# A change to a kernel

A Trainium2 kernel in Tile. Each change is traced through the code before it is run; then its result is given, and at the end why.

## The inputs

From the reference program:

~~~python
D_MODEL = 1024
BATCH = 1
SEQ = 1024
DEPTH = 1
GRID_W = 64
HEAD_DIM = 64
D_MIX = D_MODEL
A_HEADS = 8
A_KV_HEADS = 2
B_HEADS = 8
A_WIDTH = A_HEADS * HEAD_DIM
A_KV_WIDTH = A_KV_HEADS * HEAD_DIM
B_WIDTH = B_HEADS * HEAD_DIM
SPLITS = (A_WIDTH, A_KV_WIDTH, A_KV_WIDTH, A_WIDTH, B_WIDTH, B_WIDTH, B_WIDTH, B_WIDTH)
D_IN = sum(SPLITS)
Q_BLOCK = 128
AXIS_DIM = HEAD_DIM // 2
ROPE_PAIRS = AXIS_DIM // 2
ROPE_THETA = 10000.0
NA_KH = 8
NA_KW = 16
NA_COL_BLOCK = 16
NA_BAND = NA_COL_BLOCK + NA_KW
EPS = 1e-6
kernel_name = "hymba_gqa_axialrope_natten_encoder"
_drawn_inputs = setup_inputs
def setup_inputs(seed: int = 0) -> dict:
    key = jax.random.key(seed)
    ks = jax.random.split(key, 9)
    x = jax.random.normal(ks[0], (BATCH, SEQ, D_MODEL), jnp.float32)
    norm_gain = 1.0 + 0.02 * jax.random.normal(ks[1], (DEPTH, D_MODEL), jnp.float32)
    w_in = jax.random.normal(ks[2], (DEPTH, D_MODEL, D_IN), jnp.float32) * D_MODEL ** -0.5
    q_norm_a = 1.0 + 0.02 * jax.random.normal(ks[3], (DEPTH, HEAD_DIM), jnp.float32)
    k_norm_a = 1.0 + 0.02 * jax.random.normal(ks[4], (DEPTH, HEAD_DIM), jnp.float32)
    na_rpb = 0.02 * jax.random.normal(ks[5], (DEPTH, B_HEADS, 2 * NA_KH - 1, 2 * NA_KW - 1), jnp.float32)
    w_out = jax.random.normal(ks[6], (DEPTH, D_MIX, D_MODEL), jnp.float32) * D_MIX ** -0.5
    final_norm_gain = 1.0 + 0.02 * jax.random.normal(ks[7], (D_MODEL,), jnp.float32)
    return {"x": x, "norm_gain": norm_gain, "w_in": w_in, "q_norm_a": q_norm_a,
            "k_norm_a": k_norm_a, "na_rpb": na_rpb, "w_out": w_out,
            "final_norm_gain": final_norm_gain}
def setup_inputs(seed=0):
    import zlib
    import numpy as np
    out = dict(_drawn_inputs(seed))
    spreads = {}
    factors = {'norm_gain': 8.0,
     'q_norm_a': 8.0,
     'k_norm_a': 8.0,
     'na_rpb': 34.614,
     'final_norm_gain': 8.194}
    for name, (base, spread) in spreads.items():
        noise = np.random.default_rng([zlib.crc32(name.encode()), seed]).standard_normal(out[name].shape)
        drawn = base * np.exp(spread * noise) if base else spread * noise
        out[name] = __import__('jax').numpy.asarray(drawn.astype(out[name].dtype))
    for name, factor in factors.items():
        out[name] = (out[name] * factor).astype(out[name].dtype)
    return out
~~~

## The kernel

This version passes the check below. Parts that the changes do not touch are left out, as marked.

~~~python
from contextlib import ExitStack
import numpy as np
import concourse.bass as bass
import concourse.tile as tile
from concourse import mybir
from concourse._compat import with_exitstack
F32 = mybir.dt.float32
F16 = mybir.dt.float16
BF16 = mybir.dt.bfloat16
AF = mybir.ActivationFunctionType
OP = mybir.AluOpType
AX = mybir.AxisListType
PSUM = bass.MemoryType.PSUM
P = 128
KC = 8
NU = 8
GC = 256
NH = 8
D = 64
NX = 4
ALO = 960
SKEW_A, SKEW_B = 4, 5
FILL_A = [(4, 4.2), (7, 3.4)]
FILL_A_END = 3
FILL_B = [(12, 3.4), (24, 3), (2, 2.5)]
FILL_B_END = 3
SPLIT_AT = (39, 55, 56)
SPLIT_DELAY = (1, 2, 1, 3)
NEG = -1.0e38
EPS = 1e-6
LN_P = 14.0 * float(np.log(2.0))
AREA = 34816
SLOTS = {"both": (16384, 2048, 4), "qc": (24576, 2048, 2), "stg1": (28672, 2048, 3), "stg": (16384, 2048, 4),
         "t": (0, 1536, 5), "ptb": (7680, 1536, 5), "ob": (15360, 1024, 1), "th": (22528, 10240, 2), "y": (22528, 2048, 1),
         "p32": (AREA + 14336, 1536, 2)}
BIAS = {(0, 0): ("ar", 16384), (0, 1): ("rq", 8192), (1, 0): 0, (1, 1): 1}
KVA, QA, QB, KB, VB, GA, GB = 0, 1, 3, 5, 7, 11, 9
ROW0 = [min(max(r - 4, 0), 8) for r in range(16)]
class Flow:
    def __init__(self):
        self.slot = 0
        self.due = {}
        self.queue = []
        self.credit = 0.0
    def at(self, delay, pos, fn, *a):
        self.due.setdefault((self.slot + delay, pos), []).append((fn, a))
    def run(self, pos):
        for fn, a in self.due.pop((self.slot, pos), []):
            fn(*a)
    def add(self, *gens):
        self.queue += gens
    def fill(self, n):
        self.credit += n
        while self.credit >= 1.0 and self.queue:
            try:
                next(self.queue[0])
                self.credit -= 1.0
            except StopIteration:
                self.queue.pop(0)
        if not self.queue:
            self.credit = 0.0
    def step(self, n, first=None, second=None, last=None):
        self.run("pre")
        if first:
            first()
        self.run("mid")
        if second:
            second()
        self.run("post")
        self.fill(n)
        if last:
            last()
        self.run("end")
        self.slot += 1
@with_exitstack
def kernel_body(ctx: ExitStack, tc: tile.TileContext, x: bass.AP, w: bass.AP, wo: bass.AP,
# ... lines 77 to 79 left out
    act, dve, pool, pe, sp = nc.scalar, nc.vector, nc.gpsimd, nc.tensor, nc.sync
    one = ctx.enter_context(tc.tile_pool(name="one", bufs=1))
    wraw = ctx.enter_context(tc.tile_pool(name="wraw", bufs=2))
    whl = ctx.enter_context(tc.tile_pool(name="whl", bufs=2))
    tiny = ctx.enter_context(tc.tile_pool(name="tiny", bufs=8))
    ps_s = ctx.enter_context(tc.tile_pool(name="ps_s", bufs=2, space=PSUM))
    ps_v = ctx.enter_context(tc.tile_pool(name="ps_v", bufs=2, space=PSUM))
    ps_p = ctx.enter_context(tc.tile_pool(name="ps_p", bufs=2, space=PSUM))
    ctx.enter_context(tc.manual_schedule(engines={pe.engine}))
    fl = Flow()
    at = fl.at
    def dap(t, off, ap):
        return bass.AP(tensor=t.tensor, offset=t.offset + off, ap=ap)
    def rows_of(t, u, width, off, n):
        return dap(t, 8 * u * width + off, [[64 * width, 16], [width, 8], [1, n]])
    ar = one.tile([P, 17, 512], F32, name="ar").rearrange("p a b -> p (a b)")
    rq = one.tile([P, 9, 512], F32, name="rq").rearrange("p a b -> p (a b)")
    def carve(store, off, shape, dt):
        n = 4 if dt == F32 else 2
        t = store[:, off // 4:off // 4 + int(np.prod(shape)) * n // 4]
        t = t if n == 4 else t.bitcast(dt)
        if len(shape) == 1:
            return t
        names = "abcdef"[:len(shape)]
        return t.rearrange(f"p ({' '.join(names)}) -> p {' '.join(names)}", **dict(zip(names, shape)))
    def area(off, shape, dt):
        return carve(ar, off, shape, dt)
    turn = {}
    def slot(kind, shape, dt):
        off, size, n = SLOTS[kind]
        k = turn[kind] = turn.get(kind, -1) + 1
        off += k % n * size
        return area(off, shape[1:], dt) if off < AREA else carve(rq, off - AREA, shape[1:], dt)
    def w4(i, shape, dt, name):
        if i >= 4:
            return area((i - 4) * 4096, shape[1:], dt)
        return one.tile(shape, dt, tag=f"w{i}", name=name)
    def r6(i, shape, dt, name):
        if i >= 2:
            return carve(rq, (i - 2) * 6144, shape[1:], dt)
        return one.tile(shape, dt, tag=f"r{i}", name=name)
    def tn(name, n=1, tag="t"):
        return tiny.tile([P, n], F32, tag=tag, name=name)
    raw, wp, late, x2 = {}, {}, {}, {}
    def load_w(g):
        if g == 15:
            t = x2["a"] = wraw.tile([P, 2, 1024], F32, tag="raw", name="x2a")
            for u in range(2):
                x2[u] = t[:, u]
                load_x2(u)
            return
        raw[g] = wraw.tile([P, KC, GC], F32, tag="raw", name=f"raw{g}")
        if g in gate:
            pool.tensor_copy(raw[g][:, 0, :1], xr[gate[g]][:, 1:])
        pool.dma_start(raw[g], w[g] if g < 13 else wo[g - 13])
    xts, gate = [], {}
    ident = one.tile([P, NH, 1024], F16, tag="khh", name="ident").bitcast(F32).rearrange("p a b -> p (a b)")[:, :P]
    ones = area(0, [P], F32)[:1]
    grow = one.tile([P, 1024], F32, tag="gain", name="gain_i")[:1]
    gain = ps_s.tile([P, 1024], F32, tag="s", name="gain_p")
    dve.memset(ones, 1.0)
    mh = one.tile([P, NU], F32, name="mh")
    pool.memset(mh, -0.5)
    qkg = one.tile([P, 4, D], F32, name="qkg")
    def load_x(u):
        xts.append(w4(u % NX, [P, 1024], F32, f"x{u}"))
        (act if u == 0 else sp).dma_start(xts[u], rows_of(x, u, 1024, 0, 1024))
    sp.dma_start(grow, dap(gain_in, 0, [[1024, 1], [1, 1024]]))
    load_x(0)
    sp.dma_start(ident, colmask[:, 384:])
    for c in range(2):
        cs = slice(c * 512, (c + 1) * 512)
        pe.matmul(gain[:, cs], ones, grow[:, cs], start=True, stop=True)
    raw[0] = wraw.tile([P, KC, GC], F32, tag="raw", name="raw0")
    for i in range(2):
        sp.dma_start(raw[0][:, 4 * i:4 * i + 4], w[0, :, 4 * i:4 * i + 4])
    load_x(1)
    raw[1] = wraw.tile([P, KC, GC], F32, tag="raw", name="raw1")
    def load_w1(*cs):
        for i in cs:
            sp.dma_start(raw[1][:, 2 * i:2 * i + 2], w[1, :, 2 * i:2 * i + 2])
    load_w1(*range(2))
    sm = one.tile([P, 96], F32, name="sm")
    S_, RC, EC = 0, 17, 34
    GX, GXI, GQ, GK, SCA = 51, 52, 53, 54, 55
    SCB, NSB, FB, VF = 56, 58, 60, 62
    G2 = 70
    def col(i, n=1):
        return sm[:, i:i + n]
    def scale_gain():
        dve.tensor_reduce(out=col(GXI), in_=gain, axis=AX.X, op=OP.max, apply_absolute_value=True)
        dve.tensor_scalar(col(GXI), col(GXI), 1e-30, 2.0 ** -10, op0=OP.max, op1=OP.mult)
        dve.reciprocal(col(GX), col(GXI))
    tabs = one.tile([P, 4, NU, D], F32, tag="klo", name="tabs")
    def tables_in():
        sp.dma_start(qkg, dap(qk_gain, 0, [[0, P], [D, 4], [1, D]]))
        for k in range(2):
            sp.dma_start(tabs[:, k], rope[k])
    def tables():
        for k, dst in ((0, GQ), (2, GK)):
            dve.tensor_reduce(out=col(dst), in_=qkg[:, k, :], axis=AX.X, op=OP.max, apply_absolute_value=True)
            dve.tensor_scalar(col(dst), col(dst), 1e-30, 2.0 ** -12, op0=OP.max, op1=OP.mult)
        dve.tensor_tensor(col(SCA), col(GQ), col(GK), op=OP.mult)
        dve.tensor_scalar(col(SCA), col(SCA), 0.125, None, op0=OP.mult)
        for dst in (GQ, GK):
            dve.reciprocal(col(dst), col(dst))
        for k in range(4):
            dve.tensor_scalar(qkg[:, k, :], qkg[:, k, :], col(GQ if k < 2 else GK), None, op0=OP.mult)
    def scale_tab(k):
        pool.tensor_tensor(tabs[:, k], tabs[:, k % 2], qkg[:, k:k + 1, :].to_broadcast([P, NU, D]), op=OP.mult)
    hT = [one.tile([P, KC, 1024], F16, tag=f"hT{i}", name=f"hT{i}") for i in range(2)]
    xhl, xr = {}, {}
    def x_sq(u, e):
        xhl[u] = one.tile([P, 1024], BF16, tag=f"m{u % 4}", name=f"xsq{u}")
        xr[u] = tn(f"xs{u}", 2, "xs")
        junk = xhl[u]
        if e is act:
            act.activation(junk, xts[u], AF.Square, accum_out=xr[u][:, :1])
        else:
            dve.tensor_tensor_reduce(out=junk, in0=xts[u], in1=xts[u], scale=1.0, scalar=0.0, op0=OP.mult,
                                     op1=OP.add, accum_out=xr[u][:, :1])
    def x_rs(u):
        t = xr[u]
        dve.tensor_scalar(t[:, :1], t[:, :1], 1.0 / 1024, EPS, op0=OP.mult, op1=OP.add)
        pool.tensor_tensor(t[:, 1:], t[:, :1], mh[:, :1], op=OP.pow)
        pool.tensor_tensor(t[:, 1:], t[:, 1:], col(GX), op=OP.mult)
    def x_y(u):
        dve.scalar_tensor_tensor(xts[u], xts[u], xr[u][:, 1:], gain, op0=OP.mult, op1=OP.mult)
    xps = [ps_s.tile([P, 1024], F32, tag="s", name="xT"), [ps_v.tile([P, 512], F32, tag="pv", name=f"xT{i}") for i in range(2)]]
    def x_halves(u):
        t = xps[u % 2]
        for i, a in enumerate(t if u % 2 else [t]):
            n = a.shape[1] // P
            yield a.rearrange("p (k t) -> p k t", t=P), [h[:, i * n:(i + 1) * n, u * P:(u + 1) * P] for h in hT]
    def x_t(u):
        k = 0
        for a, _ in x_halves(u):
            for i in range(a.shape[1]):
                pe.transpose(a[:, i], xts[u][:, k * P:(k + 1) * P], ident)
                k += 1
    def x_hi(u):
        for a, h in x_halves(u):
            act.activation(h[0], a, AF.Copy)
    def x_lo(u):
        for a, h in x_halves(u):
            dve.tensor_tensor(h[1], a, h[0], op=OP.subtract)
    ahead = []
    def proj_tile(name):
        return ahead.pop(0) if ahead else ps_p.tile([P, 2, GC], F32, tag="pj", name=name)
    wss = {}
    def prep_a(g):
        if g < 15:
            t = whl.tile([P, 2, KC, GC], F16, tag="whl", name=f"whl{g}")
        else:
            if g == 15:
                late["w"] = one.tile([P, 2, 2, KC, GC], F16, tag="hT0", name="whl15")
            t = late["w"][:, g - 15]
        wp[g] = (t[:, 0], t[:, 1])
        wss[g] = tn(f"wss{g}", 1, "ws")
        if g:
            act.activation(wp[g][0].bitcast(BF16), raw[g], AF.Square, accum_out=wss[g])
            return
        late["half"] = tn("wssh", 1, "ws")
        act.activation(wp[g][0][:, :4].bitcast(BF16), raw[g][:, :4], AF.Square, accum_out=late["half"])
    def prep_a2(g):
        dve.tensor_tensor_reduce(out=wp[g][0][:, 4:].bitcast(BF16), in0=raw[g][:, 4:], in1=raw[g][:, 4:], scale=1.0,
                                 scalar=late["half"], op0=OP.mult, op1=OP.add, accum_out=wss[g])
    def prep_b(g):
        pt = ahead.append(proj_tile(f"wt{g}")) or ahead[-1]
        pe.matmul(pt[:, 0, :1], mh[:, :1].to_broadcast([P, P]), wss[g], start=True, stop=True)
        dve.tensor_scalar(wss[g], pt[:, 0, :1], -2.0 ** -27, 1e-30, op0=OP.mult, op1=OP.add)
        pool.tensor_tensor(col(S_ + g), wss[g], mh[:, :1], op=OP.pow)
    def prep_c(g):
        for i in range(0, KC, KC // 2):
            s = slice(i, i + KC // 2)
            act.activation(wp[g][0][:, s], raw[g][:, s], AF.Copy, scale=col(S_ + g))
    def prep_d(g):
        ready.add(g)
        n = KC if g == 0 else KC // 2
        for i in range(0, KC, n):
            s = slice(i, i + n)
            dve.scalar_tensor_tensor(wp[g][1][:, s], raw[g][:, s], col(S_ + g), wp[g][0][:, s], op0=OP.mult, op1=OP.subtract)
        if g > 1:
            prep_e(g)
        if g == 15:
            load_x2(4)
            load_x2(5)
    ready = set()
    def prep_e(g):
        dve.reciprocal(col(RC + g), col(S_ + g))
        if g < 13:
            dve.tensor_scalar(col(RC + g), col(RC + g), col(GXI), None, op0=OP.mult)
        if g in (KVA, QA, QA + 1):
            t = col(EC + g)
            dve.reciprocal(t, col(RC + g))
            dve.tensor_tensor(t, t, t, op=OP.mult)
            dve.tensor_scalar(t, t, EPS, None, op0=OP.mult)
        if g >= GB and g < 13:
            dve.tensor_scalar(col(G2 + g - GB), col(RC + g), 0.5, None, op0=OP.mult)
        if g == KB + 1:
            fin_scales()
        if g == GB + 1:
            vfac()
    def prep(g):
        if g == 2:
            at(5, "pre", prep_a, g)
            at(5, "end", prep_b, g)
            at(6, "pre", prep_c, g)
            at(6, "post", prep_d, g)
            at(7, "pre", load_w, g + 2)
            return
        d = 0 if g < 4 else 2 if g == 4 else 1
        at(d + 1, "pre", prep_a, g)
        at(d + 2, "post", prep_b, g)
        at(d + 3, "pre", prep_c, g)
        at(d + 3, "post", prep_d, g)
        if g + 2 < 17:
            at(d + 4, "pre", load_w, g + 2)
    def fin_scales():
        for hh in range(2):
            t = col(SCB + hh)
            dve.tensor_tensor(t, col(RC + QB + hh), col(RC + KB + hh), op=OP.mult)
            dve.tensor_scalar(t, t, 2.0 ** 28 / 8, None, op0=OP.mult)
            dve.tensor_scalar(col(NSB + hh), t, -1.0, None, op0=OP.mult)
        dve.reciprocal(col(FB, 2), col(SCB, 2))
    def vfac():
        for hh in range(2):
            t = tn(f"vf{hh}", 1, "ws")
            dve.tensor_tensor(t, col(RC + VB + hh), col(G2 + hh), op=OP.mult)
            dve.tensor_scalar(col(VF + 4 * hh, 4), t.to_broadcast([P, 4]), 2.0 ** 14, None, op0=OP.mult)
    def chunks(ops, n):
        for i in range(0, len(ops), n):
            for o in ops[i:i + n]:
                pe.matmul(*o[0], **o[1])
            yield
    def proj_pair(g, up, lhs, evac):
        pt = proj_tile(f"pj{g}_{up}")
        assert g in ready
        hi, lo = wp[g]
        trips = ((0, hi), (0, lo), (1, hi))
        if (g, up) in ((KVA, 0), (QA, 0)):
            seq = [(k, a, b) for a, b in ((0, hi), (1, hi), (0, lo)) for k in range(KC)]
        else:
            seq = [(k, a, b) for k in range(KC) for a, b in trips]
        for i in range(2):
            ops = [((pt[:, i], lhs(a, k, 2 * up + i), b[:, k]), dict(start=n == 0, stop=n == 23))
                   for n, (k, a, b) in enumerate(seq)]
            yield from chunks(ops, 6)
        evac(pt)
    def from_h(a, k, u):
        return hT[a][:, k, u * P:(u + 1) * P]
    kTa = r6(0, [P, NU, 3, P], F16, "kTa")
    va = r6(1, [P, NU, 2, 2, D], F16, "va")
    qTa = [carve(rq, 8192 * i, [NU, 4, P], F16) for i in range(2)]
    def norm_rope(g, up, src, nh, kq, done):
        n = 2 * nh
        s3 = src.rearrange("p a (h d) -> p a h d", d=D)
        if g == KVA:
            both = slot("both", [P, 2, 2, nh, D], F32)
        else:
            both = w4((0, 1, 8, 9)[up] if g == QA + 1 else 4 + up, [P, 2, 2, nh, D], F32, f"qn{g}_{up}")
        qn, t2 = both[:, 0], both[:, 1]
        sq = t2
        t = tiny.tile([P, 2, NU], F32, tag="t8", bufs=4, name=f"nt{g}_{up}")
        def a():
            act.activation(qn, s3, AF.Copy)
            act.activation(sq, s3, AF.Square)
        def b():
            dve.tensor_reduce(out=t[:, 0, :n], in_=sq.rearrange("p a h d -> p (a h) d"), axis=AX.X, op=OP.add)
            dve.tensor_scalar(t[:, 0, :n], t[:, 0, :n], 1.0 / D, col(EC + g), op0=OP.mult, op1=OP.add)
            pool.tensor_tensor(t[:, 1, :n], t[:, 0, :n], mh[:, :n], op=OP.pow)
        def c():
            rs = t[:, 1, :n].rearrange("p (a h) -> p a h", a=2)[:, :, :, None].to_broadcast([P, 2, nh, D])
            dve.tensor_tensor(qn, qn, rs, op=OP.mult)
            C = tabs[:, 2 * kq, 2 * up:2 * up + 2, None, :].to_broadcast([P, 2, nh, D])
            Sn = tabs[:, 2 * kq + 1, 2 * up:2 * up + 2, None, :].to_broadcast([P, 2, nh, D])
            for a0, b0 in ((0, 32), (32, 0)):
                pool.tensor_tensor(t2[:, :, :, a0:a0 + 32], qn[:, :, :, b0:b0 + 32], Sn[:, :, :, a0:a0 + 32],
                                   op=OP.mult)
            qc = slot("qc", [P, 2, nh, D], F32)
            dve.tensor_tensor(qc, qn, C, op=OP.mult)
            pool.tensor_tensor(qn, qc, t2, op=OP.add)
        at(1, "pre", a)
        at(1, "mid", b)
        at(1, "post", c)
        done(qn)
    def qa_gen(hh, up):
        def evac(pt):
            g = QA + hh
            stg = slot("stg1", [P, 2, 4, P], F16)
            a, b = (0, D) if hh == 0 else (D, 0)
            def fin(q):
                at(2, "pre", lambda: act.activation(stg[:, :, :, a:a + D], q, AF.Copy))
                at(2, "mid", lambda: dve.tensor_tensor(stg[:, :, :, b:b + D], q, stg[:, :, :, a:a + D], op=OP.subtract))
                def tr():
                    sp.dma_start_transpose(qTa[hh][:, 2 * up:2 * up + 2].rearrange("p i h t -> p (i h) t"),
                                           stg.rearrange("p i a b -> p (i a b)"))
                at(2, "post", tr)
            norm_rope(g, up, pt, 4, 0, fin)
        yield from proj_pair(QA + hh, up, from_h, evac)
    def kva_gen(up):
        def evac(pt):
            stg = slot("stg1", [P, 2, 3, P], F16)
            vs = pt[:, :, P:].rearrange("p a (h d) -> p a h d", d=D)
            at(1, "pre", lambda: act.activation(va[:, 2 * up:2 * up + 2, :, 0, :], vs, AF.Copy, scale=2.0 ** -14))
            def vlo():
                for i in range(2):
                    dve.scalar_tensor_tensor(va[:, 2 * up + i, :, 1, :], vs[:, i], 2.0 ** -14,
                                             va[:, 2 * up + i, :, 0, :], op0=OP.mult, op1=OP.subtract)
            at(1, "mid", vlo)
            def fin(k):
                def hi():
                    act.activation(stg[:, :, :2, :D], k, AF.Copy)
                    act.activation(stg[:, :, :2, D:], k, AF.Copy)
                at(2, "pre", hi)
                at(2, "mid", lambda: dve.tensor_tensor(stg[:, :, 2, :].rearrange("p a (h d) -> p a h d", d=D), k,
                                                       stg[:, :, :2, :D], op=OP.subtract))
                def tr():
                    sp.dma_start_transpose(kTa[:, 2 * up:2 * up + 2].rearrange("p i a t -> p (i a) t"),
                                           stg.rearrange("p i a b -> p (i a b)"))
                at(2, "post", tr)
            norm_rope(KVA, up, pt[:, :, :P], 2, 1, fin)
        yield from proj_pair(KVA, up, from_h, evac)
    qTb = [[one.tile([P, 4, 4, P], F16, tag=f"q{i}{R}", name=f"qTb{i}{R}") for R in range(2)] for i in range(2)]
    def qb_gen(hh, up):
        def evac(pt):
            stg = slot("stg", [P, 2, 2, 2, 2, D], F16)
            p4 = pt.rearrange("p a (h e d) -> p a h e d", e=2, d=D)
            def hi():
                for e in range(2):
                    act.activation(stg[:, :, :, e, e, :], p4[:, :, :, e, :], AF.Copy, scale=2.0 ** -14)
            def lo():
                for e in range(2):
                    for i in range(2):
                        dve.scalar_tensor_tensor(stg[:, i, :, e, 1 - e, :], p4[:, i, :, e, :], 2.0 ** -14,
                                                 stg[:, i, :, e, e, :], op0=OP.mult, op1=OP.subtract)
                j = 2 * up % 4
                sp.dma_start_transpose(qTb[hh][up // 2][:, j:j + 2].rearrange("p j h t -> p (j h) t"),
                                       stg.rearrange("p i a b c d -> p (i a b c d)"))
            at(1, "pre", hi)
            at(1, "mid", lo)
        yield from proj_pair(QB + hh, up, from_h, evac)
    khs = {}
    def kb_gen(hh, pr, R):
        if "klo" not in late:
            late["klo"] = one.tile([P, 4, 1024], F16, tag="klo", name="klo")
            late["khh"] = one.tile([P, NH, 1024], F16, tag="khh", name="khh")
        klo = late["klo"]
        hi, lo = wp[KB + hh]
        pt = proj_tile(f"kb{hh}_{pr}_{R}").rearrange("p a b -> p (a b)")
# ... lines 430 to 441 left out
        at(1, "mid", lambda: dve.scalar_tensor_tensor(klo[:, pp, cs], pt, 2.0 ** -14, kt[:, cs],
                                                      op0=OP.mult, op1=OP.subtract))
        if R == 1:
            def cp():
                for e in range(2):
                    for half in range(2):
                        sp.dma_start(late["khh"][half * D:(half + 1) * D, 2 * pp + e], kt[e * D:(e + 1) * D])
            at(1, "post", cp)
    vb = [carve(rq, 0, [NU, 4, 2, D], F16), area(24576, [NU, 4, 2, D], F16)]
    def vb_gen(hh, up):
        def evac(pt):
            v = vb[hh][:, 2 * up:2 * up + 2]
            p4 = pt.rearrange("p a (h d) -> p a h d", d=D)
            at(1, "pre", lambda: act.activation(v[:, :, :, 0, :], p4, AF.Copy, scale=2.0 ** -14))
            def lo():
                for i in range(2):
                    dve.scalar_tensor_tensor(v[:, i, :, 1, :], p4[:, i], 2.0 ** -14, v[:, i, :, 0, :],
                                             op0=OP.mult, op1=OP.subtract)
            at(1, "mid", lo)
        yield from proj_pair(VB + hh, up, from_h, evac)
    mixA, mixB = {}, {}
    def g_gen(g, up, mix, cols, isb):
        def evac(pt):
            th = slot("th", [P, 2, GC], F32)
            at(1, "pre", lambda: act.activation(th, pt, AF.Tanh, scale=col(G2 + g - GB)))
            m = mix[up][:, :, cols]
            def mul():
                if isb:
                    dve.scalar_tensor_tensor(m, th, 1.0, pt, op0=OP.add, op1=OP.mult)
                    ready.add((up, cols.start))
                    return
                dve.scalar_tensor_tensor(th, th, 1.0, pt, op0=OP.add, op1=OP.mult)
                dve.scalar_tensor_tensor(m, th, col(G2 + g - GB), m, op0=OP.mult, op1=OP.mult)
            at(1, "mid", mul)
            if g == GA + 1 and up < 2:
                for i in range(2):
                    at(SPLIT_DELAY[2 * up + i], "post", os_a, 2 * up + i)
                    at(SPLIT_DELAY[2 * up + i] + 1, "pre", os_b, 2 * up + i)
                    at(SPLIT_DELAY[2 * up + i] + 1, "post", os_c, 2 * up + i)
            if g == GA + 1 and up == 3:
                at(1, "post", alloc_x2)
        yield from proj_pair(g, up, from_h, evac)
    def group(g, gens):
        def first(gen):
            prep(g + 1)
            yield from gen
        return [first(gens[0]) if g < 16 else gens[0], *gens[1:]]
    pv, sums, pts, hls = {}, {}, {}, {}
    def a_qk(i, hh, u, h):
        s = ps_s.tile([P, 1024], F32, tag="s", name=f"s{hh}_{u}_{h}")
        q = qTa[hh][:, u, h]
        for c in range(2):
            pe.matmul(s[:, c * 512:(c + 1) * 512], q, kTa[:, 4 * c:4 * c + 4, hh], start=True, stop=False)
        r0 = hh * D
        for c in range(2):
            pe.matmul(s[:, c * 512:(c + 1) * 512], q[r0:r0 + D], kTa[r0:r0 + D, 4 * c:4 * c + 4, 2], start=False,
                      stop=True)
        if h == 0:
            sums[hh, u] = tn(f"sum{hh}_{u}", 4, "sum")
        nm = tn(f"nm{hh}_{u}_{h}")
        dve.tensor_reduce(out=nm, in_=s, axis=AX.X, op=OP.max, negate=True)
        pool.tensor_scalar(nm, nm, col(SCA), LN_P, op0=OP.mult, op1=OP.add)
        hl = w4(2 + i % 3, [P, 2, 1024], F16, f"p{hh}_{u}_{h}")
        p32 = w4(i % 2, [P, 1024], F32, f"p32{hh}_{u}_{h}")
        act.activation(hl[:, 0], s, AF.Exp, bias=nm, scale=col(SCA))
        act.activation(p32, s, AF.Exp, bias=nm, scale=col(SCA), accum_out=sums[hh, u][:, h:h + 1])
        hls[hh, u, h] = (hl, p32)
    def a_lo(i, hh, u, h):
        hl, p32 = hls.pop((hh, u, h))
        for e, c in ((dve, slice(0, ALO)), (pool, slice(ALO, 1024))):
            e.tensor_tensor(hl[:, 1, c], p32[:, c], hl[:, 0, c], op=OP.subtract)
        if i % 4 == 3:
            pt = one.tile([P, 16, P], F16, tag="gain", name=f"pt{hh}_{u}_{h}")
        else:
            pt = w4(5 + i % 4, [P, 16, P], F16, "pt")
        sp.dma_start_transpose(pt, hl.rearrange("p a b -> p (a b)"))
        pts[hh, u, h] = pt
    def a_pv(i, hh, u, h):
        if h == 0:
            pv[hh, u] = ps_v.tile([P, 512], F32, tag="pv", name=f"pv{hh}_{u}")[:, :4 * D].rearrange("p (h d) -> p h d", d=D)
        o = pv[hh, u][:, h]
        pt = pts.pop((hh, u, h))
        for kt in range(8):
            pe.matmul(o, pt[:, kt], va[:, kt, hh, 0], start=kt == 0, stop=False)
            pe.matmul(o, pt[:, kt], va[:, kt, hh, 1], start=False, stop=False)
            pe.matmul(o, pt[:, 8 + kt], va[:, kt, hh, 0], start=False, stop=kt == 7)
        if h == 3:
            def evac():
                sm4 = sums[hh, u]
                dve.reciprocal(sm4, sm4)
                dve.tensor_scalar(sm4, sm4, col(RC + KVA), 2.0 ** 14, op0=OP.mult, op1=OP.mult)
                m = mixA[u // 2][:, u % 2, hh * GC:(hh + 1) * GC].rearrange("p (h d) -> p h d", d=D)
                dve.tensor_tensor(m, pv[hh, u], sm4[:, :, None].to_broadcast([P, 4, D]), op=OP.mult)
            at(1, "mid", evac)
    bias = {}
    masks = (colmask[:, :384], headmask)
    def load_bias(ty, hh):
        to = BIAS[ty, hh]
        b = bias[ty, hh] = (r6(to, [P, 4, 384], F32, f"bias{hh}") if isinstance(to, int) else
                            carve({"ar": ar, "rq": rq}[to[0]], to[1], [4, 384], F32))
        m = slot("th", [P, 384], F32)
        sp.dma_start(b, rpb[hh])
        sp.dma_start(m, masks[ty])
        dve.scalar_tensor_tensor(b, b, col(FB + hh), m[:, None, :].to_broadcast([P, 4, 384]), op0=OP.mult, op1=OP.add)
    def keys(u):
        a = max(u - 1, 0)
        return a, min(u + 1, NU - 1) - a + 1
    banks = []
    def bank(kind):
        if not banks:
            two = [ps_s.tile([P, 2, 512], F32, tag="s", name=f"sb{i}") for i in range(2)]
            banks.extend(t[:, i] for t in two for i in range(2))
            banks.extend(ps_v.tile([P, 512], F32, tag="pv", name=f"pvb{i}") for i in range(2))
        k = turn[kind] = turn.get(kind, -1) + 1
        return banks[k % 3 if kind == "sb" else 3 + k % 3]
    def b_qk(i, u, h):
        hh, h4i = divmod(h, 4)
# ... lines 559 to 563 left out
        r0 = (h % 2) * D
# ... lines 565 to 568 left out
        t, p32 = slot("t", [P, w], F32), slot("p32", [P, w], F32)
        hl = t.bitcast(F16).rearrange("p (a b) -> p a b", a=2)
# ... lines 571 to 575 left out
        act.activation(p32, t, AF.Exp, bias=mx, scale=col(SCB + hh), accum_out=sums["b", u][:, h:h + 1])
        act.activation(hl[:, 0], t, AF.Exp, bias=mx, scale=col(SCB + hh))
        hls["b", u, h] = (hl, p32)
    def b_lo(i, u, h):
        hl, t = hls.pop(("b", u, h))
        dve.tensor_tensor(hl[:, 1], t, hl[:, 0], op=OP.subtract)
        pt = slot("ptb", [P, 2 * keys(u)[1], P], F16)
        sp.dma_start_transpose(pt, hl.rearrange("p a b -> p (a b)"))
        pts["b", u, h] = pt
    def b_pv(i, u, h):
        hh = h // 4
# ... lines 587 to 590 left out
        pt = pts.pop(("b", u, h))
# ... lines 592 to 595 left out
        if h % 4 == 3:
            def evac():
                assert (u // 2, hh * GC) in ready
                s4 = sums["b", u][:, 4 * hh:4 * hh + 4]
                dve.reciprocal(s4, s4)
                dve.tensor_tensor(s4, s4, col(VF + 4 * hh, 4), op=OP.mult)
                ot = slot("ob", [P, 4, D], F32)
                dve.tensor_tensor(ot, pv["b", u, hh], s4[:, :, None].to_broadcast([P, 4, D]), op=OP.mult)
                m = mixB[u // 2][:, u % 2, hh * GC:(hh + 1) * GC].rearrange("p (h d) -> p h d", d=D)
                pool.tensor_tensor(m, m, ot, op=OP.mult)
            at(1, "mid", evac)
    mT, rws, osp = {}, {}, {}
    def mixed(u):
        return mixA[u // 2][:, u % 2], mixB[u // 2][:, u % 2]
    def os_a(u):
        t = rws[u] = tn(f"os{u}", 4, "os")
        hl = one.tile([P, 2, 1024], F16, tag=f"q{u % 2}0", name=f"mhl{u}")
        osp[u] = [hl[:, 0], hl[:, 1]]
        for i, m in enumerate(mixed(u)):
            act.activation(osp[u][0][:, i * 512:(i + 1) * 512].bitcast(BF16), m, AF.Square, accum_out=t[:, i:i + 1])
        dve.tensor_tensor(t[:, 0:1], t[:, 0:1], t[:, 1:2], op=OP.add)
        dve.tensor_scalar(t[:, 0:1], t[:, 0:1], 2.0 ** -30, 1e-36, op0=OP.mult, op1=OP.add)
        pool.tensor_tensor(t[:, 2:3], t[:, 0:1], mh[:, :1], op=OP.pow)
    def os_b(u):
        t, (hi, lo) = rws[u], osp[u]
        for i, m in enumerate(mixed(u)):
            act.activation(hi[:, i * 512:(i + 1) * 512], m, AF.Copy, scale=t[:, 2:3])
        dve.reciprocal(t[:, 3:4], t[:, 2:3])
        for i, m in enumerate(mixed(u)):
            c = slice(i * 512, (i + 1) * 512)
            dve.scalar_tensor_tensor(lo[:, c], m, t[:, 2:3], hi[:, c], op0=OP.mult, op1=OP.subtract)
    def os_c(u):
        mT[u] = [m.bitcast(F16).rearrange("p (a b) -> p a b", b=P) for m in mixed(u)]
        for k in range(2):
            sp.dma_start_transpose(mT[u][k], osp[u][k])
    def alloc_x2():
        c = one.tile([P, 2, 2, 1024], F32, tag="hT1", name="x2b")
        raw[15] = c[:, 0].rearrange("p a (b c) -> p (a b) c", c=GC)
        for u in range(2, NU):
            x2[u] = x2["a"][:, u - 6] if u > 5 else c[:, int(u < 4), u % 2]
        for u in (2, 3):
            pool.tensor_copy(x2[u][:, :1], rws[3][:, 3:4])
            load_x2(u)
        pool.dma_start(raw[15], wo[2])
    def load_x2(u):
        pool.dma_start(x2[u], rows_of(x, u, 1024, 0, 1024))
    def out_gen(jobs, done=()):
        pt = proj_tile(f"po{jobs[0][0]}_{jobs[0][1]}")
        rw = tn(f"rw{jobs[0][0]}_{jobs[0][1]}", 2, "rw")
        for i, (u, g) in enumerate(jobs):
            dve.tensor_tensor(rw[:, i:i + 1], rws[u][:, 3:4], col(RC + g), op=OP.mult)
            assert g in ready
            hi, lo = wp[g]
            seq = [(mT[u][a][:, k], b[:, k]) for k in range(KC) for a, b in ((0, hi), (0, lo), (1, hi))]
            yield from chunks([((pt[:, i], l, r), dict(start=n == 0, stop=n == 23))
                               for n, (l, r) in enumerate(seq)], 6)
        def add():
            for i, (u, g) in enumerate(jobs):
                cs = slice((g - 13) * GC, (g - 12) * GC)
                dve.scalar_tensor_tensor(x2[u][:, cs], pt[:, i], rw[:, i:i + 1], x2[u][:, cs], op0=OP.mult, op1=OP.add)
        at(1, "mid", add)
        for u, h in done:
            at(1, "post", fin_a, u, h)
            if h:
                at(1, "post", fin_b, u)
    fts = {}
    def fin_a(u, h):
        if h == 0:
            fts[u] = (tn(f"of{u}", 4, "of"), slot("y", [P, 2, 512], BF16))
        t, y = fts[u]
        act.activation(y[:, h], x2[u][:, h * 512:(h + 1) * 512], AF.Square, accum_out=t[:, h:h + 1])
    def fin_b(u):
        t = fts[u][0]
        dve.tensor_tensor(t[:, 2:3], t[:, 0:1], t[:, 1:2], op=OP.add)
        dve.tensor_scalar(t[:, 2:3], t[:, 2:3], 1.0 / 1024, EPS, op0=OP.mult, op1=OP.add)
        pool.tensor_tensor(t[:, 3:], t[:, 2:3], mh[:, :1], op=OP.pow)
        for h in range(2):
            cs = slice(h * 512, (h + 1) * 512)
            dve.scalar_tensor_tensor(x2[u][:, cs], x2[u][:, cs], t[:, 3:], gout[:, cs], op0=OP.mult, op1=OP.mult)
            (act if u == 7 and h else sp).dma_start(rows_of(out, u, 1024, h * 512, 512), x2[u][:, cs])
        if u < 2:
            load_x2(u + 6)
    UP = range(4)
    PAIR = 8.0
    with tc.manual_schedule(engines={act.engine, dve.engine, pool.engine, sp.engine}):
        x_sq(0, act)
        scale_gain()
        prep_a(0)
        load_x(2)
        load_w1(2, 3)
        x_rs(0)
        x_y(0)
        x_t(0)
        prep_a2(0)
        prep_b(0)
        x_hi(0)
        x_sq(1, act)
        load_x(3)
        x_lo(0)
        prep_c(0)
        x_rs(1)
        x_y(1)
        x_t(1)
        prep_d(0)
        x_hi(1)
        prep_a(1)
        x_lo(1)
        tables_in()
        x_sq(2, act)
        load_x(4)
        x_rs(2)
        x_y(2)
        load_x(5)
        x_sq(3, act)
        prep_e(0)
        x_rs(3)
    k, q = [kva_gen(up) for up in UP], group(1, [qa_gen(0, up) for up in UP])
    fl.add(k[0], q[0], k[1], q[1], k[2], k[3], q[2], q[3], *group(2, [qa_gen(1, up) for up in UP]))
    fl.fill(4)
    prep_b(1)
    fl.step(4)
    x_t(2)
    x_hi(2)
    prep_c(1)
    x_y(3)
    x_lo(2)
    x_t(3)
    x_hi(3)
    prep_d(1)
    x_lo(3)
    tables()
    scale_tab(2)
    x_sq(4, act)
    x_rs(4)
    x_y(4)
    prep_e(1)
    fl.step(PAIR)
    x_t(4)
    x_hi(4)
    x_sq(5, act)
    load_x(6)
    x_rs(5)
    x_y(5)
    scale_tab(0)
    x_lo(4)
    x_t(5)
    x_hi(5)
    x_lo(5)
    x_sq(6, act)
    load_x(7)
    x_rs(6)
    x_y(6)
    scale_tab(3)
    gate[2] = 6
    load_w(2)
    fl.step(PAIR)
    x_t(6)
    x_hi(6)
    x_sq(7, act)
    x_rs(7)
    x_y(7)
    x_lo(6)
    x_t(7)
    x_hi(7)
    x_lo(7)
    scale_tab(1)
    gate[3] = 7
    load_w(3)
    for p in range(2):
        fl.step(PAIR)
    for p in range(7):
        fl.step(PAIR)
    fl.add(*group(3, [qb_gen(0, up) for up in UP]))
    fl.add(*group(4, [qb_gen(1, up) for up in UP]))
    fl.add(*group(5, [kb_gen(0, pr, R) for pr in range(2) for R in range(2)]))
    fl.add(*group(6, [kb_gen(1, pr, R) for pr in range(2) for R in range(2)]))
    def bias_gen():
        at(8, "pre", load_bias, 0, 0)
        return
        yield
    fl.add(bias_gen())
    fl.add(*group(7, [vb_gen(0, up) for up in UP]))
    fl.add(*group(8, [vb_gen(1, up) for up in UP]))
    for up in UP:
        mixA[up] = one.tile([P, 2, 512], F32, tag=f"m{up}", name=f"mA{up}")
    def run_units(units, skew, qk, lo, pvf, n, hooks=None, drain=True):
        m = len(units)
        for i in range(m + (skew if drain else 0)):
            first = (lambda: qk(i, *units[i])) if i < m else None
            second = (lambda: lo(i - 1, *units[i - 1])) if 1 <= i <= m else None
            last = (lambda: pvf(i - skew, *units[i - skew])) if i >= skew else None
            if hooks:
                hooks(i)
            fl.step(n(i), first, second, last)
    ua = [(hh, u, h) for hh in range(2) for u in range(NU) for h in range(4)]
    def rates(head, rest):
        per = [r for n, r in head for _ in range(n)]
        return lambda i: per[i] if i < len(per) else rest
    n_head = sum(n for n, _ in FILL_A)
    mid = (6 * 32 - sum(n * r for n, r in FILL_A) - FILL_A_END * SKEW_A) / (64 - n_head) + 0.02
    run_units(ua, SKEW_A, a_qk, a_lo, a_pv, rates(FILL_A + [(64 - n_head, mid)], FILL_A_END))
    fl.fill(1000)
    gout = one.tile([P, 1024], F32, tag="gain", name="gain_o")
    sp.dma_start(gout, dap(gain_out, 0, [[0, P], [1, 1024]]))
    for up in UP:
# ... lines 801 to 806 left out
    def hooks(i):
        for k, (ty, hh) in enumerate(((0, 1), (1, 0), (1, 1))):
            if i == k:
                load_bias(ty, hh)
# ... lines 811 to 814 left out
    def out_row(u):
        last = ([out_gen([(u, 15), (u, 16)], [(u, 1)])] if u < NU - 1 else
                [out_gen([(u, 15)]), out_gen([(u, 16)], [(u, 1)])])
        return out_gen([(u, 13), (u, 14)], [(u, 0)]), *last
    def hooks2(i):
        hooks(i)
        for u, k in zip((4, 5, 6), SPLIT_AT):
            if i - SKEW_B == k:
                at(1, "post", os_a, u)
                at(2, "pre", os_b, u)
                at(3, "pre", os_c, u)
# ... lines 826 to 839 left out
def _columns():
    perm = np.array([a * 32 + h * 16 + i for h in range(2) for a in range(2) for i in range(16)])
    qa = np.concatenate([h * 64 + perm for h in range(8)])
    ka = 512 + np.concatenate([h * 64 + perm for h in range(2)])
    va = np.arange(640, 768)
    seg = lambda a: np.arange(a, a + 512)
    cols = np.concatenate([ka, va, qa, seg(1280), seg(1792), seg(2304), seg(2816), seg(768)])
    return cols, perm
# ... lines 848 to 856 left out
    r0 = np.array(ROW0)
# ... lines 858 to 863 left out
def _spread_bias(rpb):
    dr = np.clip(np.arange(16)[None] - np.arange(16)[:, None] + 7, 0, 14)
    dc = (np.arange(24)[None] - np.arange(8)[:, None] + 7).reshape(8, 3, 8)
    b = rpb[:, dr[:, None, None, :, None], dc[None, :, :, None, :]]
    return b.reshape(2, 4, 128, 384).transpose(0, 2, 1, 3)
def _layout(x, norm_gain, w_in, q_norm_a, k_norm_a, na_rpb, w_out, final_norm_gain):
    cols, perm = _columns()
    rope, cm = _shape_tables()
    swap = np.concatenate([perm[32:], perm[:32]])
    w = np.asarray(w_in)[0][:, cols].reshape(8, 128, 13, 256).transpose(2, 1, 0, 3)
    wo = np.asarray(w_out)[0].reshape(8, 128, 4, 256).transpose(2, 1, 0, 3)
    q, k = np.asarray(q_norm_a)[0], np.asarray(k_norm_a)[0]
    return {
        "x": np.asarray(x)[0], "w": w, "wo": wo, "gain_in": np.asarray(norm_gain)[0],
        "gain_out": np.asarray(final_norm_gain), "qk_gain": np.stack([q[perm], q[swap], k[perm], k[swap]]),
        "rpb": _spread_bias(np.asarray(na_rpb)[0]), "rope": rope, "colmask": np.concatenate([cm[:, :384], np.eye(128, dtype=np.float32)], 1), "headmask": cm[:, 384:],
    }
_INS = ["x", "w", "wo", "gain_in", "gain_out", "qk_gain", "rpb", "rope", "colmask", "headmask"]
_OUTS = [((1, 1024, 1024), "float32")]
def kernel(**inputs):
# ... lines 884 to 890 left out
    for name in _INS:
        a = np.ascontiguousarray(laid[name])
        arrays[f"in_{name}_dram"] = a
        args.append(nc.dram_tensor(f"in_{name}_dram", a.shape, _mybir.dt.from_np(a.dtype), kind="ExternalInput").ap())
    for i, (shape, dtype) in enumerate(_OUTS):
        dt = _mybir.dt.from_np(np.dtype(dtype))
        args.append(nc.dram_tensor(f"out_{i}_dram", shape, dt, kind="ExternalOutput").ap())
# ... lines 898 to 903 left out
~~~

## The check

Each version is built for the chip and then run in the instruction-level simulator with its race detector on. The run must end, and the outputs must be finite and agree with the reference within bounds. A version can fail by a data race, a semaphore race, a deadlock, NaN or inf, wrong values, a read of memory that it has not written, or a refusal by the build. The simulator fills memory that was never written with NaN and refuses most reads of bytes that still belong to an earlier tile. Tile gives a tile its slot at its first write; tiles of one tag take their slots in the order in which the code first writes them, while other ready work may be reordered; a deadlock over slots is found when the kernel is built. The race detector takes semaphore waits and drains, with what follows from them, as order. Queue order serves between TensorE's matmuls and transposes, except in the row-tile case below; on another engine it does not order a compute instruction's write after an earlier compute instruction's read, whatever the distance. It also counts as data races, when nothing orders them, two engines on one PSUM bank and 32-partition quadrant, reads included; two matmuls from different row tiles of one tiling mode into one bank and quadrant; and two Pool instructions in which different Q7 cores both read or both write the same 16 partitions, the cores being counted from each operand's start partition. A wait on an engine's compute instruction covers its earlier compute instructions. Most reads of SBUF or PSUM bytes last written under another tensor's name are refused, padding included.

## Change 1, to the kernel above

~~~diff
--- before.py
+++ after.py
@@ -18,7 +18,6 @@
 NH = 8
 D = 64
 NX = 4
-ALO = 960
 SKEW_A, SKEW_B = 4, 5
 FILL_A = [(4, 4.2), (7, 3.4)]
 FILL_A_END = 3
@@ -122,12 +121,6 @@
         return tiny.tile([P, n], F32, tag=tag, name=name)
     raw, wp, late, x2 = {}, {}, {}, {}
     def load_w(g):
-        if g == 15:
-            t = x2["a"] = wraw.tile([P, 2, 1024], F32, tag="raw", name="x2a")
-            for u in range(2):
-                x2[u] = t[:, u]
-                load_x2(u)
-            return
         raw[g] = wraw.tile([P, KC, GC], F32, tag="raw", name=f"raw{g}")
         if g in gate:
             pool.tensor_copy(raw[g][:, 0, :1], xr[gate[g]][:, 1:])
@@ -246,7 +239,8 @@
                                  scalar=late["half"], op0=OP.mult, op1=OP.add, accum_out=wss[g])
     def prep_b(g):
         pt = ahead.append(proj_tile(f"wt{g}")) or ahead[-1]
-        pe.matmul(pt[:, 0, :1], mh[:, :1].to_broadcast([P, P]), wss[g], start=True, stop=True)
+        top = [a.bitcast(BF16)[:, 1:2] for a in (mh[:, :1], wss[g])]
+        pe.matmul(pt[:, 0, :1], top[0].to_broadcast([P, P]), top[1], start=True, stop=True)
         dve.tensor_scalar(wss[g], pt[:, 0, :1], -2.0 ** -27, 1e-30, op0=OP.mult, op1=OP.add)
         pool.tensor_tensor(col(S_ + g), wss[g], mh[:, :1], op=OP.pow)
     def prep_c(g):
@@ -255,15 +249,17 @@
             act.activation(wp[g][0][:, s], raw[g][:, s], AF.Copy, scale=col(S_ + g))
     def prep_d(g):
         ready.add(g)
-        n = KC if g == 0 else KC // 2
+        n = KC // 2
         for i in range(0, KC, n):
             s = slice(i, i + n)
             dve.scalar_tensor_tensor(wp[g][1][:, s], raw[g][:, s], col(S_ + g), wp[g][0][:, s], op0=OP.mult, op1=OP.subtract)
         if g > 1:
             prep_e(g)
-        if g == 15:
-            load_x2(4)
-            load_x2(5)
+        if g > 14:
+            t = wraw.tile([P, 2, 1024], F32, tag="raw", name=f"x2{g}")
+            for i in range(2):
+                x2[2 * g - 26 + i] = t[:, i]
+                load_x2(2 * g - 26 + i)
     ready = set()
     def prep_e(g):
         dve.reciprocal(col(RC + g), col(S_ + g))
@@ -331,6 +327,7 @@
     kTa = r6(0, [P, NU, 3, P], F16, "kTa")
     va = r6(1, [P, NU, 2, 2, D], F16, "va")
     qTa = [carve(rq, 8192 * i, [NU, 4, P], F16) for i in range(2)]
+    klo1 = carve(rq, 16384, [NU, P], F16)
     def norm_rope(g, up, src, nh, kq, done):
         n = 2 * nh
         s3 = src.rearrange("p a (h d) -> p a h d", d=D)
@@ -379,7 +376,8 @@
         yield from proj_pair(QA + hh, up, from_h, evac)
     def kva_gen(up):
         def evac(pt):
-            stg = slot("stg1", [P, 2, 3, P], F16)
+            both = slot("stg1", [P, 8, P], F16)
+            stg, stg_l = both[:, :6].rearrange("p (i a) b -> p i a b", a=3), both[:, 6:]
             vs = pt[:, :, P:].rearrange("p a (h d) -> p a h d", d=D)
             at(1, "pre", lambda: act.activation(va[:, 2 * up:2 * up + 2, :, 0, :], vs, AF.Copy, scale=2.0 ** -14))
             def vlo():
@@ -392,11 +390,16 @@
                     act.activation(stg[:, :, :2, :D], k, AF.Copy)
                     act.activation(stg[:, :, :2, D:], k, AF.Copy)
                 at(2, "pre", hi)
-                at(2, "mid", lambda: dve.tensor_tensor(stg[:, :, 2, :].rearrange("p a (h d) -> p a h d", d=D), k,
-                                                       stg[:, :, :2, :D], op=OP.subtract))
+                def lo():
+                    for h, to in ((0, stg[:, :, 2]), (1, stg_l)):
+                        dve.tensor_tensor(to.rearrange("p i (e d) -> p i e d", d=D),
+                                          k[:, :, h, None, :].to_broadcast([P, 2, 2, D]),
+                                          stg[:, :, h].rearrange("p i (e d) -> p i e d", d=D), op=OP.subtract)
+                at(2, "mid", lo)
                 def tr():
                     sp.dma_start_transpose(kTa[:, 2 * up:2 * up + 2].rearrange("p i a t -> p (i a) t"),
-                                           stg.rearrange("p i a b -> p (i a b)"))
+                                           both[:, :6].rearrange("p a b -> p (a b)"))
+                    sp.dma_start_transpose(klo1[:, 2 * up:2 * up + 2], stg_l.rearrange("p a b -> p (a b)"))
                 at(2, "post", tr)
             norm_rope(KVA, up, pt[:, :, :P], 2, 1, fin)
         yield from proj_pair(KVA, up, from_h, evac)
@@ -492,10 +495,9 @@
         q = qTa[hh][:, u, h]
         for c in range(2):
             pe.matmul(s[:, c * 512:(c + 1) * 512], q, kTa[:, 4 * c:4 * c + 4, hh], start=True, stop=False)
-        r0 = hh * D
         for c in range(2):
-            pe.matmul(s[:, c * 512:(c + 1) * 512], q[r0:r0 + D], kTa[r0:r0 + D, 4 * c:4 * c + 4, 2], start=False,
-                      stop=True)
+            pe.matmul(s[:, c * 512:(c + 1) * 512], q, klo1[:, 4 * c:4 * c + 4] if hh else kTa[:, 4 * c:4 * c + 4, 2],
+                      start=False, stop=True)
         if h == 0:
             sums[hh, u] = tn(f"sum{hh}_{u}", 4, "sum")
         nm = tn(f"nm{hh}_{u}_{h}")
@@ -508,8 +510,7 @@
         hls[hh, u, h] = (hl, p32)
     def a_lo(i, hh, u, h):
         hl, p32 = hls.pop((hh, u, h))
-        for e, c in ((dve, slice(0, ALO)), (pool, slice(ALO, 1024))):
-            e.tensor_tensor(hl[:, 1, c], p32[:, c], hl[:, 0, c], op=OP.subtract)
+        dve.tensor_tensor(hl[:, 1], p32, hl[:, 0], op=OP.subtract)
         if i % 4 == 3:
             pt = one.tile([P, 16, P], F16, tag="gain", name=f"pt{hh}_{u}_{h}")
         else:
@@ -629,14 +630,12 @@
         for k in range(2):
             sp.dma_start_transpose(mT[u][k], osp[u][k])
     def alloc_x2():
-        c = one.tile([P, 2, 2, 1024], F32, tag="hT1", name="x2b")
-        raw[15] = c[:, 0].rearrange("p a (b c) -> p (a b) c", c=GC)
-        for u in range(2, NU):
-            x2[u] = x2["a"][:, u - 6] if u > 5 else c[:, int(u < 4), u % 2]
-        for u in (2, 3):
-            pool.tensor_copy(x2[u][:, :1], rws[3][:, 3:4])
+        c = one.tile([P, 4, 1024], F32, tag="hT1", name="x2b")
+        for u in range(4):
+            x2[u] = c[:, u]
+            if u > 1:
+                pool.tensor_copy(x2[u][:, :1], rws[3][:, 3:4])
             load_x2(u)
-        pool.dma_start(raw[15], wo[2])
     def load_x2(u):
         pool.dma_start(x2[u], rows_of(x, u, 1024, 0, 1024))
     def out_gen(jobs, done=()):
@@ -673,8 +672,6 @@
             cs = slice(h * 512, (h + 1) * 512)
             dve.scalar_tensor_tensor(x2[u][:, cs], x2[u][:, cs], t[:, 3:], gout[:, cs], op0=OP.mult, op1=OP.mult)
             (act if u == 7 and h else sp).dma_start(rows_of(out, u, 1024, h * 512, 512), x2[u][:, cs])
-        if u < 2:
-            load_x2(u + 6)
     UP = range(4)
     PAIR = 8.0
     with tc.manual_schedule(engines={act.engine, dve.engine, pool.engine, sp.engine}):
@@ -683,87 +680,91 @@
         prep_a(0)
         load_x(2)
         load_w1(2, 3)
+        load_x(3)
+        tables_in()
         x_rs(0)
         x_y(0)
         x_t(0)
+        load_x(4)
         prep_a2(0)
+        x_sq(1, act)
+        x_rs(1)
         prep_b(0)
         x_hi(0)
-        x_sq(1, act)
-        load_x(3)
-        x_lo(0)
-        prep_c(0)
-        x_rs(1)
         x_y(1)
         x_t(1)
+        load_x(5)
+        prep_c(0)
+        x_lo(0)
         prep_d(0)
         x_hi(1)
         prep_a(1)
         x_lo(1)
-        tables_in()
+        k, q = [kva_gen(up) for up in UP], group(1, [qa_gen(0, up) for up in UP])
+        fl.add(k[0], q[0], k[1], q[1], k[2], q[2], k[3], q[3], *group(2, [qa_gen(1, up) for up in UP]))
+        fl.fill(4)
         x_sq(2, act)
-        load_x(4)
+        prep_b(1)
         x_rs(2)
+        prep_c(1)
         x_y(2)
-        load_x(5)
+        fl.step(4)
+        x_t(2)
+        load_x(6)
+        tables()
+        scale_tab(2)
+        scale_tab(3)
+        prep_d(1)
         x_sq(3, act)
+        x_rs(3)
+        x_hi(2)
+        x_y(3)
+        x_lo(2)
         prep_e(0)
-        x_rs(3)
-    k, q = [kva_gen(up) for up in UP], group(1, [qa_gen(0, up) for up in UP])
-    fl.add(k[0], q[0], k[1], q[1], k[2], k[3], q[2], q[3], *group(2, [qa_gen(1, up) for up in UP]))
-    fl.fill(4)
-    prep_b(1)
-    fl.step(4)
-    x_t(2)
-    x_hi(2)
-    prep_c(1)
-    x_y(3)
-    x_lo(2)
-    x_t(3)
-    x_hi(3)
-    prep_d(1)
-    x_lo(3)
-    tables()
-    scale_tab(2)
-    x_sq(4, act)
-    x_rs(4)
-    x_y(4)
-    prep_e(1)
-    fl.step(PAIR)
-    x_t(4)
-    x_hi(4)
-    x_sq(5, act)
-    load_x(6)
-    x_rs(5)
-    x_y(5)
-    scale_tab(0)
-    x_lo(4)
-    x_t(5)
-    x_hi(5)
-    x_lo(5)
-    x_sq(6, act)
-    load_x(7)
-    x_rs(6)
-    x_y(6)
-    scale_tab(3)
-    gate[2] = 6
-    load_w(2)
-    fl.step(PAIR)
-    x_t(6)
-    x_hi(6)
-    x_sq(7, act)
-    x_rs(7)
-    x_y(7)
-    x_lo(6)
-    x_t(7)
-    x_hi(7)
-    x_lo(7)
-    scale_tab(1)
-    gate[3] = 7
-    load_w(3)
-    for p in range(2):
+        fl.fill(4)
+        x_t(3)
+        load_x(7)
+        scale_tab(0)
+        scale_tab(1)
+        fl.step(4)
+        x_hi(3)
+        x_lo(3)
+        prep_e(1)
+        x_sq(4, act)
+        x_rs(4)
+        x_y(4)
         fl.step(PAIR)
-    for p in range(7):
+        load_w(2)
+        x_t(4)
+        x_hi(4)
+        x_lo(4)
+        x_sq(5, act)
+        x_rs(5)
+        x_y(5)
+        fl.fill(4)
+        x_t(5)
+        fl.step(4)
+        x_hi(5)
+        x_lo(5)
+        x_sq(6, act)
+        x_rs(6)
+        x_y(6)
+        fl.step(PAIR)
+        load_w(3)
+        x_t(6)
+        x_hi(6)
+        x_lo(6)
+        x_sq(7, act)
+        x_rs(7)
+        x_y(7)
+        fl.fill(4)
+        x_t(7)
+        fl.step(4)
+        x_hi(7)
+        x_lo(7)
+        for p in range(2):
+            fl.step(PAIR)
+    for p in range(4):
         fl.step(PAIR)
     fl.add(*group(3, [qb_gen(0, up) for up in UP]))
     fl.add(*group(4, [qb_gen(1, up) for up in UP]))
~~~

### Trace

1. The diff, in order.
 - `ALO` goes; `a_lo` becomes one DVE subtract over 1024 columns.
 - `load_w`: the `g == 15` branch goes, so raw15 comes from tag "raw" (2 slots).
 - `prep_b`: the matmul takes the upper bf16 halves of `mh` and `wss`.
 - `prep_d`: always two halves; for g of 15 and 16 it makes an x2 tile in tag "raw".
 - `klo1`: new carve of `rq` at byte 16384, written in `kva_gen` and read in `a_qk`.
 - `kva_gen`: the staging becomes [P, 8, P], with two transposes.
 - `alloc_x2`: x2[0..3] lie in tag "hT1". `fin_b` loses its reload.
 - Prologue: reordered, queue order k0,q0,k1,q1,k2,q2,k3,q3, and the `with tc.manual_schedule(...)` block on act, dve, pool and sp now runs through the two last `fl.step(PAIR)`. The loop after it has 4 steps instead of 7.

2. `a_lo`: does the single DVE subtract cover what two engines wrote? `hl[:, 1]`, `p32` and `hl[:, 0]` are all 1024 wide, so every byte that the transpose reads is written by DVE. Closed.

3. `prep_b`: is the bf16 half a legal and meaningful operand? `bitcast(BF16)` of a [P,1] fp32 gives two columns, and column 1 is the upper half, at a 2-byte offset, which suits the element size. −0.5 is exact in it. `wss` loses at most about one part in 128, but `col(S_ + g)` derives from the result and `prep_e` takes its reciprocal for RC, so the scale cancels. Closed.

4. `klo1` and staging: is there room, and who writes first? [8,128] F16 is 2048 bytes, 16384 to 18432, and `rq` holds 9·512·4 = 18432. qTa takes 0 to 16384. `p32` lies at 14336 to 17408 of `rq`, in the later B phase. The staging is 8·128·2 = 2048 bytes, the "stg1" slot size. `lo` writes both low parts from `stg[:, :, h]`, which `hi` wrote in both halves, and the transposes follow in "post". With q holding high and low halves, the product over 128 rows gives (q high + q low) times k low, for either head. Closed.

5. Weight and x2 slots at the end: does x2_15 follow raw16? `load_w(16)` falls at prep(14)+5 "pre", and `prep_d(15)` at prep(15)+4 "post". One slot between the two preps is enough. hT1 is 16384 bytes, equal to 4·1024·4. x2 indices 4,5 and 6,7 come from 2g−26. The lines that place groups 13 to 16 are partly left out; nothing printed contradicts the order.

6. The prologue by hand. A pair is 2 × 24/6 = 8 yields, and its evac runs only at the next `next`, which needs credit.
 - `fill(4)` and `step(4)` at slot 0: k0, in wt0 (popped from `ahead`).
 - `fill(4)` at slot 1: k0's evac (due slots 2, 3); then q0 starts, and its `first` calls `prep(2)` at slot 1. `step(4)` ends q0, in wt1.
 - slot 2: k0's reads in "pre" and "mid", then q0's evac and k1.
 - slot 3: k1's evac, q1 over `fill(4)` and `step(4)`. slot 4: q1's evac, k2. slot 5: k2's evac (due 6), q2.
 - slot 6: k2's reads in "pre"; in the fill, q2's evac (reads due at slot 7 "pre") and all of k3.
 - slot 7: the second of the two last `fl.step(PAIR)` inside the block.
 `tabs` is safe here: `scale_tab(2)` and `(3)` precede `(0)` and `(1)`, and hT columns for each pair are written before its matmuls.

7. Does an early pair block? q1's chunks in `fill(4)` need q0's PSUM tile, read by ACT at slot 3 "pre". Before that read ACT has x_hi(4), x_sq(5) and k0's `hi`. None waits on q1 or on x_t(5), which stands behind q1 on PE. That pair gets through.

8. Does `prep(2)` block? Its special branch is `at(5, "pre", prep_a, g)`, `at(5, "end", prep_b, g)`, `at(6, "pre", prep_c, g)`. Registered at slot 1, these are slots 6, 6 "end" and 7 "pre". At slot 6 "end" `proj_tile("wt2")` makes a third "pj" tile from `bufs=2`. The tile order is wt0, wt1, k1, q1, k2, q2, k3, wt2. k3 took k2's slot. wt2 needs q2's, whose only readers are the two ACT operations of `a` in `norm_rope`, `act.activation(qn, s3, AF.Copy)` and the Square.

9. What stands ahead of those on ACT? The list for (7, "pre") is in registration order: `prep_c(2)` from slot 1, k2's `hi` from slot 5, q2's `a` from slot 6. `prep_c(2)` uses `scale=col(S_ + g)`, written by Pool's pow on `wss`, which DVE writes from `pt[:, 0, :1]`, which the wt2 matmul writes. So:
 - the wt2 matmul waits for q2's `a`;
 - q2's `a` stands behind `prep_c(2)` in ACT's order;
 - `prep_c(2)` waits for Pool, DVE and the wt2 matmul.
 That is a cycle.

10. Can anything break it? The same three-tile moment existed before: k3 evacuated at slot 6, `prep_c(2)` ahead of k3's `a` at slot 7. There the block on ACT ended after `x_rs(3)`, so ACT's ready work could move ahead of `prep_c(2)`. Now slots 6 and 7 lie inside the block naming `act.engine`, so ACT's written order should hold. ACT's queue is strict FIFO by the Trainium skill's PSUM page, so nothing overtakes at run time either. Tile order forbids wt2 another slot, and k3's evac comes only in slot 7's fill.

11. Do other preps share this? prep(3) onward put `prep_b` in "post", after the "pre" reads and before the fill, so only one tile is outstanding then. Only g = 2 uses "end".

12. Forecast: the numeric, space and first-write checks close. The cycle between ACT's written order and the two "pj" slots is met on every schedule that keeps that order, and is found when the kernel is built. The remaining doubt is how strictly the block pins ACT. A deadlock is expected.

Verdict before the run: it deadlocks (chance of passing: 8 in 100).

### Result

The version deadlocked.

~~~text
DeadlockException: Deadlock detected!
Tile x2b_6560 (needed by I-6561, InstDMACopy from kernel.py::640) is waiting for a slot of tag 'hT1' of pool 'one' (bufs=1); all of that tag's slots are held by hT1_104.
Tile bias1_4921 (needed by I-4922, InstDMACopy from kernel.py::544) is waiting for a slot of tag 'r1' of pool 'one' (bufs=1); all of that tag's slots are held by va_109.
Tile bias0_4890 (needed by I-4891, InstDMACopy from kernel.py::544) is waiting for a slot of tag 'r0' of pool 'one' (bufs=1); all of that tag's slots are held by kTa_108.
Tile raw4_840 (needed by I-841, InstDMACopy from kernel.py::127) is waiting for a slot of tag 'raw' of pool 'wraw' (bufs=2); all of that tag's slots are held by raw2_425, raw3_595.
Tile whl2_692 (needed by I-694, InstActivation from kernel.py::233) is waiting for a slot of tag 'whl' of pool 'whl' (bufs=2); all of that tag's slots are held by whl0_122, whl1_179.
Tile pj0_3_712 (needed by I-713, InstMatmult from kernel.py::309) is waiting for a slot of tag 'pj' of pool 'ps_p' (bufs=2); all of that tag's slots are held by pj0_2_546, pj1_2_615.
If the tiles on a line above must be live at the same time, raise bufs= for their tag or give some of them another tag.
  line 900, in kernel: with _tile.TileContext(nc, schedule_with_timeline_sim=True) as tc:
~~~

## Trying a fix

The message's blocked pair is `whl2`, wanting a slot held by `whl0` and `whl1`, and `pj0_3`, wanting one held by `pj0_2` and `pj1_2`. `prep(2)` runs at slot 1, so its `prep_a` heads ACT's list at slot 6 "pre". k2's evac, run in slot 5, registers its ACT reads behind it. `prep_a(2)` needs `whl0`, which k3 still reads; k3 needs `pj0_2`, freed by k2's reads. The lengthened `manual_schedule` block fixes that ACT order, with k3 now after q2. The wt2 circle of step 9 stands one slot later. A repair by the delays in `prep` must put `prep_a` behind k2's reads and `prep_c` behind q2's `a`, with `prep_d` before group 2 starts in slot 8. The delays in `prep` supply all three and leave the new prologue alone. The `raw4` line follows: raw2 waits for `prep_d(2)`.

~~~diff
--- before.py
+++ after.py
@@ -279,9 +279,9 @@
     def prep(g):
         if g == 2:
-            at(5, "pre", prep_a, g)
-            at(5, "end", prep_b, g)
-            at(6, "pre", prep_c, g)
-            at(6, "post", prep_d, g)
-            at(7, "pre", load_w, g + 2)
+            at(6, "pre", prep_a, g)
+            at(6, "post", prep_b, g)
+            at(7, "pre", prep_c, g)
+            at(7, "post", prep_d, g)
+            at(8, "pre", load_w, g + 2)
             return
         d = 0 if g < 4 else 2 if g == 4 else 1
~~~

`prep_a(2)` moves to slot 7 "pre", behind k2's reads, so k3 can finish and free whl0. wt2 comes in slot 7 "post", after q2's `a`; q3 then takes that tile. `prep_c` and `prep_d` fall in slot 8, and "post" precedes the fill that asserts group 2 ready, with no slot to spare. `prep(3)` starts at slot 9. The remaining risk is a later slot or value fault that the early deadlock hid, partly in left-out lines. Chance of passing: 83 in 100.

The patched version passed the check.

The run confirms that the delays in `prep` cure the deadlock, not that the wt2 circle "stands one slot later", nor that `prep_c` "must" follow q2's `a`; the patched version was not run on a chip. "`prep(3)` starts at slot 9" is false: slot 8's fill calls it, and `prep_a(3)` falls in slot 9. Given up is one slot of lead for group 2 and raw4. Putting k3 before q2 would undo part of the change.

## Why change 1 failed

The rule that decides is the one on first writes in "The check": Tile gives a tile its slot at its first write, here the Square in `prep_a`, whose output is only scratch. A written order on ACT then makes everything behind that write wait for the old tile's last reader. Before the change, k3 came ahead of q2 and ran in slot 5, on q1's slot, and the block naming `act.engine` ended after `x_rs(3)`.

On a chip. The build stops while the instructions are being ordered, so no program exists and nothing reaches a chip.

The trace in hindsight. The outcome was reached by a wrong cause. The right parts are ACT's written order inside the longer block, and the two "pj" slots. The link named is not the one reported.

Step 6 gives slot 6 as "k2's reads in "pre"" and leaves out `prep_a(2)` ahead of them. No step asks whether "whl" has a slot for g = 2, so step 12's "first-write checks close" is false. Step 8 says "k3 took k2's slot", but in the failing build k3 never got it. Step 2 says that "every byte that the transpose reads is written by DVE", which is false: the transpose reads all of `hl`, and `hl[:, 0]` is written by `act.activation`; DVE writes `hl[:, 1]` alone.

Step 12 says that the wt2 cycle of step 9 "is met on every schedule that keeps that order". The message names no wt2, and no run shows that cycle. The patched version moves all of those calls, so its pass does not show it either. The doubt about how strictly ACT is pinned is settled for slot 6.

To carry over. When a change reorders work queues or extends a fixed engine order, check the first write into each few-slot tag, scratch outputs included: does the old tile's last reader need a result, or a slot freed by a read, that is queued behind that write on the same engine?
